# A change to a kernel

A Trainium2 kernel in raw Bass. Each change is traced through the code before it is run; then its result is given, and at the end why.

## The inputs

From the reference program:

~~~python
D_MODEL = 1024
BATCH = 1
SEQ = 1024
DEPTH = 1
DEC_BATCH = 8
DEC_SEQ = 4
PAST_LEN = 512
PAGE_SIZE = 128
SSM_WIDTH = D_MODEL // 2
SSM_GROUP = 16
N_SSM_GROUPS = SSM_WIDTH // SSM_GROUP
SSM_STATE = 64
N_HEADS = 8
HEAD_DIM = 64
ATTN_WIDTH = N_HEADS * HEAD_DIM
N_IDX_HEADS = 8
IDX_DIM = 64
TOPK_MAX = 256
Q_BLOCK = 128
N_BUCKETS = 32
MAX_DISTANCE = 128
D_FF = 4 * D_MODEL
EPS = 1e-6
IN_SPLITS = (SSM_WIDTH, ATTN_WIDTH, ATTN_WIDTH, ATTN_WIDTH, N_IDX_HEADS * IDX_DIM, IDX_DIM, N_IDX_HEADS, D_MODEL, D_MODEL)
D_IN = SSM_WIDTH + 3 * ATTN_WIDTH + N_IDX_HEADS * IDX_DIM + IDX_DIM + N_IDX_HEADS + 2 * D_MODEL
kernel_name = 'hybrid_s5_dsa_gated_decode_step'
~~~

The reference program's inputs, by name, type and shape:

~~~text
x_prompt: float32 [1, 1024, 1024]
x_sample: float32 [8, 4, 1024]
cache_k: float32 [1, 40, 128, 8, 64]
cache_v: float32 [1, 40, 128, 8, 64]
cache_kidx: float32 [1, 40, 128, 64]
state_ssm_re: float32 [1, 8, 32, 64]
state_ssm_im: float32 [1, 8, 32, 64]
page_table: int32 [8, 4]
rel_bias: float32 [32, 8]
norm1_g: float32 [1, 1024]
w_in: float32 [1, 1024, 4680]
q_norm_g: float32 [1, 64]
k_norm_g: float32 [1, 64]
ssm_a_re: float32 [1, 32, 64]
ssm_a_im: float32 [1, 32, 64]
ssm_log_dt: float32 [1, 32]
ssm_b_re: float32 [1, 32, 64, 16]
ssm_b_im: float32 [1, 32, 64, 16]
ssm_c_re: float32 [1, 32, 16, 64]
ssm_c_im: float32 [1, 32, 16, 64]
ssm_d: float32 [1, 512]
w_glu: float32 [1, 512, 512]
w_ssm_out: float32 [1, 512, 1024]
w_attn_out: float32 [1, 512, 1024]
w_o: float32 [1, 1024, 1024]
norm2_g: float32 [1, 1024]
w_up: float32 [1, 1024, 4096]
w_down: float32 [1, 4096, 1024]
~~~

## The kernel

This version passes the check below. Parts that the changes do not touch are left out, as marked.

~~~python
import math
from contextlib import ExitStack
import numpy as np
import concourse.bass as bass
from concourse import mybir
P = 128
D = 1024
KD = D // P
SEQ = 1024
NB, NS = 8, 4
T = SEQ + NB * NS
NT = SEQ // P + 1
H, HD = 8, 64
AW = H * HD
# ... lines 15 to 29 left out
TH = T // 3
# ... lines 31 to 50 left out
def own(i):
    return slice(0, P) if i < NT - 1 else slice(P - NB * NS, P)
# ... lines 53 to 66 left out
def hybrid_kernel(nc, a, outs):
# ... lines 68 to 70 left out
    def sem(name):
        return nc.alloc_semaphore(name=name)
# ... lines 73 to 89 left out
    def view_r(name, off, *dims):
        n = int(np.prod(dims))
        x = nc.alloc_sbuf_tensor_at(name, [P, n], F32R, offset=ARENA_AT + 4 * off)
        return shaped(x[:, :], dims)
    def f32(x):
        return x.bitcast(F32)
    def split_mm(out, lhs, rhs, start, stop, more=False):
        nc.tensor.matmul(out, lhs[0], rhs[0], start=start, stop=False, skip_group_check=more)
        nc.tensor.matmul(out, lhs[0], rhs[1], start=False, stop=False, skip_group_check=more)
        return nc.tensor.matmul(out, lhs[1], rhs[0], start=False, stop=stop, skip_group_check=more)
    def scratch(name, shape):
        return nc.dram_tensor(name, shape, F32, kind="Internal").ap()
    u_dram = scratch("u_dram", [AW, L, UC])
# ... lines 103 to 124 left out
    hT = (view_r("h_hi", 2200, KD, T), view_r("h_lo", 10648, KD, T))
    WC = 256
    w_raw = [view(19096 + 4096 * q, KD, WC) for q in range(2)]
    w_low = [view_r(f"w_lo{q}", 19096 + 4096 * q, KD, WC) for q in range(2)]
    w_high = [view_r(f"w_hi{q}", 21144 + 4096 * q, KD, WC) for q in range(2)]
# ... lines 130 to 245 left out
    with nc.Block() as block:
# ... lines 247 to 253 left out
        root_done = sem("s1_root")
# ... lines 255 to 399 left out
        def _(pool):
# ... lines 401 to 412 left out
            for n in range(2 * NT):
                i, k4 = divmod(n, 2)
                at_ = (slice(None), slice(4 * k4, 4 * k4 + 4), slice(i * P, i * P + tw(i)))
# ... lines 416 to 424 left out
        def _(act):
# ... lines 426 to 430 left out
            def root(i):
                act.wait_ge(mean_done, i + 1)
                n = tw(i)
                nc.scalar.activation(rstd[0:n, i:i + 1], rstd[0:n, i:i + 1], ACT.Sqrt).then_inc(root_done, 1)
# ... lines 435 to 439 left out
            def u_out(k):
# ... lines 441 to 446 left out
                if part == 2:
                    smp = bank[:, cn * L:TH].rearrange("p (b t) -> p t b", t=NS)
# ... lines 449 to 499 left out
            for n in range(3):
                act.wait_ge(mm_done, n + 1)
                cols = slice(TH * n, TH * (n + 1))
                bank = psum[:, (4 + n) % 6, 0:TH]
# ... lines 504 to 514 left out
            for n in range(12):
                m, t3 = divmod(n, 3)
# ... lines 517 to 520 left out
                nc.scalar.activation(qiT[:, m, TH * t3:TH * (t3 + 1)], psum[:, (7 + n) % 6, 0:TH], ACT.Copy).then_inc(ev_done, 1)
# ... lines 522 to 575 left out
        def _(dve):
# ... lines 577 to 587 left out
            def scale(i):
                n = tw(i)
                dve.wait_ge(root_done, i + 1)
# ... lines 591 to 744 left out
            for z in range(2):
                q = slice(32 * z, 32 * z + GI)
# ... lines 747 to 750 left out
            def select_weights():
                dve.wait_ge(wcol_in, 16 * BG * H)
                for g in range(NG):
                    for b in range(BG):
                        rb = slice(HR * b, HR * (b + 1))
# ... lines 756 to 777 left out
        def _(pe):
            mm, tr = nc.tensor.matmul, nc.tensor.transpose
# ... lines 780 to 790 left out
            def project_u(n):
# ... lines 792 to 798 left out
                for k in range(KD):
                    last = split_mm(psum[:, 2 + n % 4, 0:TH], w_parts(m // 2, k, P * (m % 2), P * (m % 2 + 1)),
                                    h_parts(k, TH * part, TH * (part + 1)), k == 0, k == KD - 1)
# ... lines 802 to 823 left out
            def bias_rows(h):
                if h >= 2:
                    pe.wait_ge(bias_ev, h - 1)
                mm(psum[:, 6 + h % 2, 0:3 * P], relbb[0:NBUCK, h, :], onehot[0:NBUCK, :],
# ... lines 828 to 830 left out
            def project(n):
                c = 2 if n < 3 else 3 + (n - 3) // 6
                m, t3 = (0, n) if n < 3 else ((n - 3) // 3 % 2, (n - 3) % 3)
# ... lines 834 to 837 left out
                for k in range(KD):
                    last = split_mm(psum[:, (4 + n) % 6, 0:TH], w_parts(c, k, P * m, P * (m + 1)),
                                    h_parts(k, TH * t3, TH * (t3 + 1)), k == 0, k == KD - 1)
# ... lines 841 to 868 left out
            for n in range(0, G // 4, 2):
                if n >= 4:
                    pe.wait_ge(kern_ev, n - 2)
                for q in range(4):
                    for r in range(2):
                        for z in range(2):
                            half = slice(64 * z, 64 * z + 64)
                            last = mm(psum[0:GI, (n + z) % 4, q * P:(q + 1) * P], Bb[half, r, 4 * (n // 2) + q, :],
# ... lines 877 to 879 left out
            def project_v(n, k):
                if n >= 1 and k == 0:
                    pe.wait_ge(v_out, n)
                last = split_mm(psum[:, 6, 0:WC], h_parts(k, tok0(n), tok0(n) + P), w_parts(5, k, 0, WC),
# ... lines 884 to 893 left out
            def prompt_units(p):
# ... lines 895 to 899 left out
                for n0 in range(0, nk_, 512):
                    n1 = min(nk_, n0 + 512)
                    for odd in range(2):
                        half = slice(64 * odd, 64 * odd + 64)
                        last = mm(psum[:, 2 * ((u + odd) % 3) + n0 // 512, 0:n1 - n0], qiT[half, h // 2, i * P:(i + 1) * P],
# ... lines 905 to 915 left out
            def sample_units():
# ... lines 917 to 919 left out
                for g in range(NG):
                    half = slice(HD * g, HD * (g + 1))
                    place = 2 * ((2 * SAMPLE + g) % 3)
                    for s_ in range(BG):
                        mm(psum[HR * s_:HR * (s_ + 1), place, :], qiS[half, BG * g + s_].rearrange("p h t -> p (h t)"),
                           kbT[s_][half, :], start=True, stop=True, tile_position=(HD * g, HR * s_))
                    for s_ in range(BG):
                        at_ = SEQ + NS * (BG * g + s_)
                        last = mm(psum[HR * s_:HR * (s_ + 1), place + 1, 0:NS],
                                  qiS[half, BG * g + s_].rearrange("p h t -> p (h t)"), kiT[half, at_:at_ + NS],
                                  start=True, stop=True, tile_position=(HD * g, HR * s_))
                    last.then_inc(unit_mm, 1)
            def sample_sums():
                pe.wait_ge(sel_done, NB)
                pe.wait_ge(relu_done, 2 * SAMPLE + 2)
                for g in range(NG):
                    for n0, n1 in ((0, PAST), (PAST, LS)):
                        last = mm(psum[0:NB * NS, SUMS + n0 // PAST, 0:n1 - n0], wsel[:, g, :], Rb[g][:, n0:n1],
                                  start=(g == 0), stop=(g == NG - 1))
                last.then_inc(sacc_done, 1)
            for pair in range(PAIRS):
                if pair == SAMPLE:
                    sample_units()
                else:
                    prompt_units(2 * pair if pair < SAMPLE else 2 * pair - 2)
                if pair == PAIRS - 1:
                    sample_sums()
                for n, k in V_OF_PAIR[pair]:
                    project_v(n, k)
                if pair in PAGE_OF_PAIR:
                    pages_T(PAGE_OF_PAIR[pair])
    nc.clear_and_free_semaphores([
        *x_in, par_loaded, g1_in, ident_done, zeroed, sq_done, mean_done, root_done, x_scaled,
        xT_done, sc_done, h_hi_done, h_lo_done, par_T, c_T, c_ev, dt_done, act_par, par_ready, u_mm, u_ev, u_st,
        tabs, kern_mm, kern_ev, kern_st, bt_T, *bt_ev, relb_done, bias_mm, bias_ev, *bias_st, dve_chain,
        pt_in, *pg_in, wi_st, v_mm, v_out, *v_st,
        wcol_in, ki_st, mm_done, ev_done, kw_T, kw_ev, wsc_done, qiS_done, unit_mm, relu_done, acc_done, pT_done, pT_ev,
        sacc_done, sel_done])
    nc.all_engine_barrier()
    st_in = view(45304 + WC, 2, P)
    Uy = view(36568, G, YC)
    M = view(40952, G, P)
    turn = view(36568, 2, GP, NC)
    turn_t = [view(o, GP * (NC // 2)) for o in (40664, 41688)]
# ... lines 964 to 969 stand in the diff
    gst = view(45048, 2, TH)
    y2 = view(32344, 4, T)
    so = view(31640, 4 * P)
    Yt = view(45860, 4, L, YC)
    Tb = view(36856, H, 2 * P)
    qT = view(39832, 4, T)
    kT = view(44056, 4, T)
    ys_raw = view(2200, 4, T)
    ysG = (view_r("ys_hi", 6424, 4, T), view_r("ys_lo", 2200, 4, T))
    masks = view(50600, 2 * (SC_WORDS // 4)).bitcast(BF16)
    WIDE = NT - 3
    wide_masks = view(50600 + sc_off[WIDE] // 2, (keys_of(WIDE) + keys_of(WIDE + 1)) // 2)
    NTK = NT - FIRST
    bits = [small(NTK) for _ in range(2)]
    keep_b, thr_b = (x.bitcast(I32) for x in bits)
    thr_f = bits[1]
    cnt = small(NTK)
    kvec = small(NTK)
    need = small(NTK)
    allow = small(NTK)
    allow2 = small(NTK)
    nudge = small(NTK)
    ONE_ULP = 2.0 ** -24 * (1 + 2.0 ** -12)
    ACT_TILES = (3, 6, 7)
    ALONE = 3
    H4 = WC // HD
    msq = small(2, H4)
    tb_in = sem("tb_in")
    def mask_of(i):
        return masks[0:tw(i), sc_off[i]:sc_off[i] + keys_of(i)]
    def counting(i):
        return all_scores[0:tw(i), 0:keys_of(i)] if i >= WIDE else wide_masks[0:tw(i), 0:keys_of(i)]
    def rounds_by_v(n):
        return ALONE + max(0, (n - 1) // 2)
    def rounds_by_gate(j):
        if j < 6:
            return ALONE + 4 + (2 * j) // 3
        if j < 27:
            return SCAN_AT + (j - 6) // 2
        return min(32, SCAN_AT + 10 + (4 * (j - 27)) // 5)
    def skew(h, rows_, cols):
# ... lines 1011 to 1017 stand in the diff
    V0 = [n if n < VA else I0 + 1 + n - VA for n in range(NT)]
    G0 = I0 + 1 + NT - VA
    Y0 = G0 + len(GJ)
    Q0 = Y0 + len(VSETS)
    L0 = Q0 + len(QJ)
    BANKS = 6
    SCAN_AT = 11
    def k_stores(n, slot):
        return len([m for m in range(2 * NT, n) if m % 3 == slot])
    with nc.Block() as block:
        mm_done = sem("s3_mm")
        out_done = sem("s3_out")
        m_zero = sem("s3_m_zero")
        m_in = sem("s3_m_in")
        uy_in = sem("s3_uy_in")
        st_loaded = sem("s3_st_loaded")
        pool_chain = sem("s3_pool_chain")
        turned = sem("s3_turned")
        scanned = sem("s3_scanned")
        v_st = [sem("s3_v_st0"), sem("s3_v_st1")]
        g_st = [sem("s3_g_st0"), sem("s3_g_st1")]
        ys_st = [sem("s3_ys_st0"), sem("s3_ys_st1")]
        yt_in = [sem(f"s3_yt_in{m}") for m in range(4)]
        gelu_done = sem("s3_gelu")
        state_T = sem("s3_state_T")
        so_done = sem("s3_so")
        so_st = sem("s3_so_st")
        masked = sem("s3_masked")
        thr_done = sem("s3_thr")
        act_counted = sem("s3_act_counted")
        dve_chain = sem("s3_dve_chain")
        sq_done = sem("s3_sq")
        mean_done = sem("s3_mean")
        root_done = sem("s3_root")
        bank_free = sem("s3_bank_free")
        nrm_done = sem("s3_nrm")
        T_done = sem("s3_T")
# ... lines 1055 to 1060 stand in the diff
        def _(sp):
            for n in range(NT):
                sp.wait_ge(out_done, V0[n] + 1)
                sp.dma_start(rows(nv, n)[:, WC:2 * WC], vst[own(n), n % 2, :]).then_inc(v_st[n % 2], 16)
                if n == VA - 1:
                    sp.wait_ge(v_st[1], 16)
                    for r, name in enumerate(("state_ssm_re", "state_ssm_im")):
                        sp.dma_start(st_in[:, r, :], a[name].rearrange("l b (g h) s -> (l b g) (h s)", h=2)).then_inc(st_loaded, 16)
            load_w(sp, 8)
            for n, (c, m, t3) in enumerate(GJ):
                if n % 6 == 5:
                    sp.wait_ge(mm_done, G0 + n + 1)
                    load_w(sp, 9 + c)
                sp.wait_ge(out_done, G0 + n + 1)
                sp.dma_start(gate_dram[2 * c + m, :, TH * t3:TH * (t3 + 1)], gst[:, n % 2, :]).then_inc(g_st[n % 2], 16)
                t = n - len(GJ) + L + 5
                if t == 0:
                    sp.wait_ge(m_zero, 1)
                if 0 <= t < L:
                    b = L - 1 - t
                    sp.dma_start(M[GI * b:GI * (b + 1), :, GI * t:P],
                                 kern_dram[:, :, 0:P - GI * t]).then_inc(m_in, 16)
                    sp.dma_start(Uy[GI * t:GI * (t + 1), :, :],
                                 u_dram.rearrange("(g i) t c -> t i g c", i=GI)[L - 1 - t][:, :, 0:YC]).then_inc(uy_in, 16)
            for z in range(2):
                gs = slice(G // 2 * z, G // 2 * (z + 1))
                sp.wait_ge(out_done, Y0 + (6, len(VSETS))[z])
                for t in range(L):
                    sp.dma_start(ys_dram.rearrange("g o t c -> t o g c")[t][:, gs],
                                 Uy[GI * t:GI * (t + 1), gs, :]).then_inc(ys_st[z], 16)
            sp.wait_ge(so_done, 1)
            for r in range(2):
                sp.dma_start((sre_p, sim_p)[r].rearrange("l b (g h) s -> (l b g) (h s)", h=2),
# ... lines 1094 to 1104 left out
            sp.dma_start(wglu, a["w_glu"].rearrange("l (k p) e -> p (l k) e", p=P)).then_inc(wglu_in, 16)
            for n, (which, c, i) in enumerate(QJ):
# ... lines 1107 to 1109 left out
                if which:
                    sp.wait_ge(nrm_done, n + 1)
                    sp.dma_start(rows(nk, i)[:, WC * c:WC * (c + 1)], nrm[own(i), n % 3, :]).then_inc(k_st[n % 3], 16)
# ... lines 1113 to 1116 left out
            for q in range(3):
                sp.wait_ge(k_st[q], 16 * k_stores(len(QJ), q))
        @block.gpsimd
        def _(pool):
            tt = nc.gpsimd.tensor_tensor
# ... lines 1122 to 1128 left out
            pool.wait_ge(out_done, I0 + 1)
            start = [S[:, r, :, NC + 1:NC + 1 + NB] for r in range(2)]
            late = [S[:, r, :, NC + 2 + NB:SC] for r in range(2)]
            a4 = [aps4[:, r, :].unsqueeze(2).broadcast_to([P, GP, NB]) for r in range(2)]
            t1, t2 = (x[:, 0:GP * NB].rearrange("p (g b) -> p g b", b=NB) for x in turn_t)
            for r, (x, y, op) in enumerate(((start[0], start[1], ALU.subtract), (start[1], start[0], ALU.add))):
                link(tt(t1, a4[0], x, ALU.mult))
                link(tt(t2, a4[1], y, ALU.mult))
                link(tt(t1, t1, t2, op))
                link(tt(ends[:, r].rearrange("p b g -> p g b"), t1, late[r], ALU.add))
            link(pool.memset(turn[:, 0, :, 0:1], 1.0))
            link(pool.memset(turn[:, 1, :, 0:1], 0.0))
            for k in range(7):
                if k == 6:
                    split_low(pool, 8)
                lo = 1 << k
                n = lo - 1
                link(pool.tensor_copy(turn[:, :, :, lo], phase[:, :, k, :]))
                if not n:
                    continue
                er, ei = (phase[:, r, k, :].unsqueeze(2).broadcast_to([P, GP, n]) for r in range(2))
                fr, fi = (turn[:, r, :, 1:lo] for r in range(2))
                t1, t2 = (x[:, 0:GP * n].rearrange("p (g c) -> p g c", c=n) for x in turn_t)
                link(tt(t1, fr, er, ALU.mult))
                link(tt(t2, fi, ei, ALU.mult))
                link(tt(turn[:, 0, :, lo + 1:2 * lo], t1, t2, ALU.subtract))
                link(tt(t1, fr, ei, ALU.mult))
                link(tt(t2, fi, er, ALU.mult))
                link(tt(turn[:, 1, :, lo + 1:2 * lo], t1, t2, ALU.add))
            pool.memset(mark, 0.0).then_inc(turned, 1)
            for n in range(9, 13):
                split_low(pool, n)
            pool.wait_ge(scanned, 1)
# ... lines 1162 to 1167 stand in the diff
            def count_until(r_end):
                while counted[0] < r_end:
                    act.wait_ge(thr_done, counted[0] + 1)
                    for i in ACT_TILES:
                        j = i - FIRST
                        nc.scalar.activation(mask_of(i), scores(i), ACT.Sign, bias=thr_f[:, j:j + 1], scale=-1.0,
                                             accum_out=cnt[:, j:j + 1]).then_inc(act_counted, 1)
                    counted[0] += 1
            def take_v(n):
                act.wait_ge(mm_done, V0[n] + 1)
                if n >= 2:
                    act.wait_ge(v_st[n % 2], 16 * (n // 2))
                nc.scalar.activation(vst[own(n), n % 2, :], psum[own(n), V0[n] % BANKS, 0:WC], ACT.Copy).then_inc(out_done, 1)
            split_high(act, 7)
            for n in range(VA):
                take_v(n)
            for n, (half, g0, cnt_) in enumerate(VSETS):
                act.wait_ge(mm_done, S0 + n + 1)
                for r in range(2):
                    ins = nc.scalar.activation(S[64 * half:64 * half + 64, r, g0:g0 + cnt_, 1:SC],
                                               psum[64 * r:64 * r + 64, (S0 + n) % BANKS, 0:cnt_ * UC]
                                               .rearrange("p (g c) -> p g c", c=UC), ACT.Copy)
                ins.then_inc(out_done, 1)
            act.wait_ge(mm_done, I0 + 1)
            act.wait_ge(out_done, I0)
            for r in range(2):
                ins = nc.scalar.activation(S[:, r, :, NC + 1:NC + 1 + NB].rearrange("p g b -> p b g"),
                                           psum[:, I0 % BANKS, r * P:(r + 1) * P].rearrange("p (b g) -> p b g", g=GP), ACT.Copy)
            ins.then_inc(out_done, 1)
            for n in range(VA, NT):
                count_until(rounds_by_v(n))
                take_v(n)
            for b in range(2):
                act.wait_ge(v_st[b], 16 * len(range(b, NT, 2)))
            split_high(act, 8)
            for j, (c, m, t3) in enumerate(GJ):
                n = G0 + j
                count_until(rounds_by_gate(j))
                act.wait_ge(mm_done, n + 1)
                if j >= 2:
                    act.wait_ge(g_st[j % 2], 16 * (j // 2))
                nc.scalar.activation(gst[:, j % 2, :], psum[:, n % BANKS, 0:TH], ACT.Sigmoid).then_inc(out_done, 1)
                if j % 6 == 1 and c:
                    split_high(act, 8 + c)
            for s_, (half, g0, cnt_) in enumerate(VSETS):
                n = Y0 + s_
                act.wait_ge(mm_done, n + 1)
                nc.scalar.activation(Uy.rearrange("p (g h) c -> p h g c", h=2)[:, half, g0:g0 + cnt_, :],
                                     psum[:, n % BANKS, 0:cnt_ * YC].rearrange("p (g c) -> p g c", c=YC),
                                     ACT.Copy).then_inc(out_done, 1)
            act.wait_ge(state_T, 1)
            nc.scalar.activation(so[0:GP, 0:2 * P], psum[0:GP, 6, 0:2 * P], ACT.Copy)
            nc.scalar.activation(so[:, 2 * P:4 * P], psum[:, 6, 2 * P:4 * P], ACT.Copy).then_inc(so_done, 1)
            def root(n):
                r = own(QJ[n][2])
                act.wait_ge(mean_done, n + 1)
                nc.scalar.activation(msq[r, n % 2, :], msq[r, n % 2, :], ACT.Sqrt).then_inc(root_done, 1)
            def evac_T(n):
                which, c, i = QJ[n]
                act.wait_ge(T_done, n + 1)
# ... lines 1228 to 1233 stand in the diff
                    act.wait_ge(mean_done, n - 1)
                nc.scalar.activation(sqb[own(i), n % 2, :], psum[own(i), (Q0 + n) % BANKS, 0:WC], ACT.Square).then_inc(sq_done, 1)
                if n % NT == 1:
                    if 16 + n // NT < len(CHUNKS):
                        split_high(act, 16 + n // NT)
                root(n)
                if n == 2:
                    for z in range(2):
                        act.wait_ge(ys_st[z], 16 * L)
                if n in (2 * NT, 2 * NT + 6):
                    for mm_ in range(n // (2 * NT + 6) * 2, n // (2 * NT + 6) * 2 + 2):
                        act.wait_ge(yt_in[mm_], 16)
                        nc.scalar.activation(y2[:, mm_, 0:SEQ].rearrange("p (c t) -> p t c", t=L), Yt[:, mm_, :, 0:NC],
# ... lines 1247 to 1258 stand in the diff
                nc.scalar.activation(sgl[:, j % 2, :], psum[:, n % BANKS, 0:TH], ACT.Sigmoid).then_inc(sig_done, 1)
        @block.tensor
        def _(pe):
            mm, tr = nc.tensor.matmul, nc.tensor.transpose
            def bank_of(n):
                if n >= BANKS:
                    p_ = n - BANKS
                    if p_ < Q0:
                        pe.wait_ge(out_done, p_ + 1)
                    elif p_ < L0:
                        pe.wait_ge(bank_free, p_ - Q0 + 1)
                    else:
                        pe.wait_ge(sig_done, p_ - L0 + 1)
                return psum[:, n % BANKS, :]
            def by_tokens(n, c, i):
                out = bank_of(n)
                if i == 0:
                    pe.wait_ge(w_lo_done, c + 1)
                for k in range(KD):
                    last = split_mm(out[:, 0:WC], h_parts(k, tok0(i), tok0(i) + P), w_parts(c, k, 0, WC), k == 0, k == KD - 1)
                last.then_inc(mm_done, 1)
            def transposes(n):
                i = QJ[n][2]
                r, w = own(i), tw(i)
                pe.wait_ge(nrm_done, n + 1)
                if n >= 2:
                    pe.wait_ge(T_ev, n - 1)
                else:
                    pe.wait_ge(so_done, 1)
                for m in range(2):
                    last = tr(psum[:, 6 + n % 2, m * P:m * P + w], nrm[r, n % 3, m * P:(m + 1) * P], ident[r, r])
                last.then_inc(T_done, 1)
# ... lines 1291 to 1293 left out
            for s_, (half, g0, cnt_) in enumerate(VSETS):
                out = bank_of(S0 + s_)
                for q in range(cnt_):
                    last = mm(out[:, q * UC:(q + 1) * UC],
# ... lines 1298 to 1304 left out
            last.then_inc(mm_done, 1)
            for n in range(VA, NT):
                by_tokens(V0[n], 6, n)
            for j, (c, m, t3) in enumerate(GJ):
                out = bank_of(G0 + j)
                if j % 6 == 0:
                    pe.wait_ge(w_lo_done, 7 + c + 1)
                for k in range(KD):
                    last = split_mm(out[:, 0:TH], w_parts(7 + c, k, P * m, P * (m + 1)),
                                    h_parts(k, TH * t3, TH * (t3 + 1)), k == 0, k == KD - 1)
                last.then_inc(mm_done, 1)
            pe.wait_ge(scanned, 1)
            pe.wait_ge(m_in, 16 * L)
            pe.wait_ge(uy_in, 16 * L)
            for s_ in range(0, len(VSETS), 2):
                _, g0, cnt_ = VSETS[s_]
                outs = [bank_of(Y0 + s_ + z) for z in range(2)]
                for q in range(cnt_):
                    for z in range(2):
                        g = 2 * (g0 + q) + z
                        mm(outs[z][:, q * YC:(q + 1) * YC], M[:, g, :], Uy[:, g, :], start=True, stop=False)
                    for r in range(2):
                        for z in range(2):
                            rs = slice(64 * z, 64 * z + 64)
                            last = mm(outs[z][:, q * YC:(q + 1) * YC], Ct[rs, r, g0 + q, 1:L + 1, :], S[rs, r, g0 + q, 0:YC],
                                      start=False, stop=(r == 1))
                            if q == cnt_ - 1 and r == 1:
                                last.then_inc(mm_done, 1)
            for r in range(2):
                tr(psum[0:GP, 6, r * P:(r + 1) * P], finp[:, r, :], ident)
                last = tr(psum[:, 6, (2 + r) * P:(3 + r) * P], ends[:, r].rearrange("p b g -> p (b g)"), ident)
            last.then_inc(state_T, 1)
            for n, (which, c, i) in enumerate(QJ):
# ... lines 1338 to 1353 stand in the diff
            chain = [0]
            def link(ins):
                chain[0] += 1
                ins.then_inc(dve_chain, 1)
                dve.wait_ge(dve_chain, chain[0])
            base_p = psum[:, 7, 0:NTK].bitcast(I32)
            allow_p = psum[:, 7, 16:16 + NTK]
            r8_p = psum[:, 7, 32:32 + GP]
            tiles = list(range(FIRST, NT))
            link(v.memset(cnt, 0.0))
            link(v.memset(kvec, float(TOPK)))
            link(v.memset(kvec[:, NTK - 1:NTK], float(TOPKS)))
            for j, i in enumerate(tiles):
                k_ = TOPK if i < NT - 1 else TOPKS
                v.memset(allow[:, j:j + 1], float(keys_of(i) - k_))
                link(v.memset(allow2[:, j:j + 1], float(keys_of(i) - (2 * k_ if i in ACT_TILES else k_))))
            link(v.tensor_copy(allow_p, allow2))
            link(v.tensor_copy(r8_p, r8))
            def count(op, of):
                for j, i in enumerate(tiles):
                    if i in of:
                        ins = v.tensor_scalar(mask_of(i), scores(i), thr_f[0:tw(i), j:j + 1], None, op, ALU.add,
                                              accum_out=cnt[0:tw(i), j:j + 1])
                return ins
            def frame(z):
                pairs = slice(GP // 2 * z, GP // 2 * (z + 1))
                return [S[:, r, pairs, 1:1 + NC] for r in range(2)] + [turn[:, r, pairs, :] for r in range(2)]
            ta, tb, tc, td = rot
            def into_real(z):
                sr, si, cr, ci = frame(z)
                v.tensor_tensor(ta, cr, sr, ALU.mult)
                link(v.tensor_tensor(tb, ci, si, ALU.mult))
                link(v.tensor_tensor(ta, ta, tb, ALU.add))
# ... lines 1387 to 1437 left out
            past = slice(0, NTK - 1)
# ... lines 1439 to 1448 left out
                link(v.tensor_tensor_scan(c, m_, m_, 0.0, ALU.add, ALU.max))
                link(v.scalar_tensor_tensor(m_, c, need[0:w, j:j + 1], m_, ALU.is_le, ALU.mult))
                link(v.scalar_tensor_tensor(m_, s_, thr_f[0:w, j:j + 1], m_, ALU.is_le, ALU.subtract))
                if i < NT - 1:
                    link(v.tensor_scalar(m_, m_, -HIDE, None, ALU.mult))
            v.memset(mark, 0.0).then_inc(masked, 1)
            def stat(n):
                r = own(QJ[n][2])
                ms = msq[r, n % 2, :]
                dve.wait_ge(sq_done, n + 1)
                if n >= 2:
                    dve.wait_ge(bank_free, n - 1)
                link(v.tensor_reduce(ms, sqb[r, n % 2, :].rearrange("p (h d) -> p h d", d=HD), AX.X, ALU.add))
                link(v.tensor_scalar(ms, ms, 1.0 / HD, EPS, ALU.mult, ALU.add))
                v.reciprocal(ms, ms).then_inc(mean_done, 1)
            def apply(n):
                which, c, i = QJ[n]
                r = own(i)
                w = tw(i)
                dve.wait_ge(root_done, n + 1)
                if n >= 3:
                    dve.wait_ge(T_done, n - 2)
                    if k_stores(n, n % 3):
                        dve.wait_ge(k_st[n % 3], 16 * k_stores(n, n % 3))
                out = nrm[r, n % 3, :].rearrange("p (h d) -> p h d", d=HD)
                v.tensor_tensor(out, psum[r, (Q0 + n) % BANKS, 0:WC].rearrange("p (h d) -> p h d", d=HD),
                                msq[r, n % 2, :].unsqueeze(2).broadcast_to([w, H4, HD]), ALU.mult).then_inc(bank_free, 1)
                dve.wait_ge(bank_free, n + 1)
                g = (qg, kg)[which]
                v.tensor_tensor(out, out, g[r, :].unsqueeze(1).broadcast_to([w, H4, HD]), ALU.mult).then_inc(nrm_done, 1)
            for n in range(len(QJ)):
                stat(n)
                if n:
# ... lines 1482 to 1494 stand in the diff
    vnew = [view(31640 + AW * b, AW) for b in range(5)]
    Pb = view(34712, 2, SEQ)
    PTs = [view(o + 512 * n, 4, P) for o in (32664, 21144) for n in range(4)]
    inv_b = [view(o, H, HD) for o in (25240, 25752)]
    inv_T = [view(o, 4, P) for o in (26264, 26776)]
    Kp = [view(o, NPG, AW) for o in (19096, 6424, 14872, 21144, 27544, 39832, 19096, 21144)]
    Vp = [view(o, NPG, AW) for o in (23192, 8472, 16920, 25240, 29592, 41880, 23192, 25240)]
    Qbd = view(48280, NB, 4, H * NS)
    TbS = view(49304, P + NS)
    eselb = view(49436, P).bitcast(BF16).rearrange("p (b h t) -> p b h t", h=H, t=NS)
    rsum = small(NT - 1, H)
    nmax = small(2)
    nmax2 = small(2, 2)
    k_in = [sem(f"k_in{q}") for q in range(NB)]
    v_in = [sem(f"v_in{q}") for q in range(NB)]
    PAIRS = [(i, m) for i in range(NT - 1) for m in range(4)]
    NPAIR = len(PAIRS)
    WIDE_ROWS = 4
    U_WIDE = 4 * WIDE_ROWS
    ON_ACT, ON_DVE = 0, 1
    groups = []
    p_groups = []
    inv_group = {}
    for u, (i, m) in enumerate(PAIRS):
        p_groups.append([])
        for hh in range(2):
            for b0 in range(0, i + 1, 4):
                eng = hh if i < WIDE_ROWS else (ON_ACT if b0 else ON_DVE)
                p_groups[u].append(len(groups))
                groups.append((u, hh, b0, min(4, i + 1 - b0), eng))
        if i and m == (1 if i < WIDE_ROWS else 0):
            inv_group[i - 1] = len(groups)
# ... lines 1527 to 1567 left out
    with nc.Block() as block:
# ... lines 1569 to 1596 left out
        def _(pool):
# ... lines 1598 to 1601 left out
            for m in range(4):
                for half in range(2):
                    rs, h = slice(64 * half, 64 * half + 64), 2 * m + half
# ... lines 1605 to 1607 left out
        def _(pe):
            mm, tr = nc.tensor.matmul, nc.tensor.transpose
# ... lines 1610 to 1620 left out
            def products(u, n0, last_span):
                i, m = PAIRS[u]
                n1 = min(keys_of(i), n0 + 512)
                for hh in range(2):
                    rs = slice(64 * hh, 64 * hh + 64)
                    ins = mm(psum[:, row_bank(u, hh) + n0 // 512, 0:n1 - n0], qT[rs, m, i * P:(i + 1) * P], kT[rs, m, n0:n1],
# ... lines 1627 to 1629 left out
            def logits(u):
# ... lines 1631 to 1635 left out
                if i < FIRST:
                    for hh in range(2):
                        mm(psum[:, row_bank(u, hh), i * P:(i + 1) * P], identb, trib, start=False,
                           stop=True).then_inc(qk_done, 1)
            def bank_free(g):
# ... lines 1641 to 1646 left out
            def turn_p(u, n):
# ... lines 1648 to 1650 left out
                bank_free(g)
# ... lines 1652 to 1654 left out
            def values(u, j0, j1):
# ... lines 1656 to 1666 left out
                for j in range(j0, j1):
                    for hh in range(2):
                        h = 2 * m + hh
                        g = [g for g in p_groups[u] if groups[g][1] == hh][j // 4]
                        last = mm(psum[64 * hh:64 * hh + 64, values_bank(i), m * P:(m + 1) * P],
# ... lines 1672 to 1675 left out
            def inverses(i):
                g = inv_group[i]
                bank_free(g)
# ... lines 1679 to 1833 left out
    o_sb = view(36264, AW)
# ... lines 1835 to 1838 left out
    wbh = [view_r(f"wb_hi{q}", o, 2, 4, P) for q, o in enumerate((37800, 40792))]
    wbl = [view_r(f"wb_lo{q}", o, 2, 4, P) for q, o in enumerate((36776, 41816))]
# ... lines 1841 to 1847 left out
    def own_rows(y, g, half):
        cols = slice(SEQ + NS * BG * g, SEQ + NS * BG * (g + 1))
# ... lines 1850 to 1854 left out
    with nc.Block() as block:
# ... lines 1856 to 1895 left out
        def _(pe):
            mm, tr = nc.tensor.matmul, nc.tensor.transpose
# ... lines 1898 to 1906 left out
            def logits(g):
                if g:
                    pe.wait_ge(exp_done, g)
                for n0, n1 in ((0, 512), (512, LS)):
                    mm(psum[:, 2 + n0 // 512, 0:n1 - n0], eselb[0:HR, BG * g:BG * (g + 1)].rearrange("p b h t -> p (b h t)"),
# ... lines 1912 to 1914 left out
                for n0, n1 in ((0, 512), (512, LS)):
                    for m in range(4):
                        for b in range(BG):
                            last = mm(psum[HR * b:HR * (b + 1), 2 + n0 // 512, 0:n1 - n0], Qbd[:, BG * g + b, m, :],
# ... lines 1919 to 1928 left out
            def values(g):
# ... lines 1930 to 1935 left out
                for j in range(NPG):
                    for b in range(BG):
                        mm(psum[HR * b:HR * (b + 1), 7, :], PTb[:, j, HR * b:HR * (b + 1)], Vp[BG * g + b][:, j, :],
                           start=(j == 0), stop=False, tile_position=(0, HR * b))
                for b in range(BG):
                    last = mm(psum[HR * b:HR * (b + 1), 7, :], PTb[0:NS, NPG, HR * b:HR * (b + 1)],
# ... lines 1942 to 2079 left out
    mixT = (view_r("mix_hi", 19800, KD, T), view_r("mix_lo", 28248, KD, T))
    gates = view(42840, 2, 2, T)
    prod = view(47064, 2, 2, TH)
    mix = view(48472, 2, TH)
# ... lines 2084 to 2086 left out
    woh = [view_r(f"wo_hi{q}", o, KD, WQ) for q, o in enumerate((38744, 40792))]
    wol = [view_r(f"wo_lo{q}", o, KD, WQ) for q, o in enumerate((36696, 42840))]
# ... lines 2089 to 2096 left out
    def wo_half(z):
        return slice(KD // 2 * z, KD // 2 * (z + 1))
    MJ = [(m, t3) for m in range(KD) for t3 in range(3)]
# ... lines 2100 to 2120 left out
    def mixing_tensor(pe):
        for n, (m, t3) in enumerate(MJ):
            if t3 == 0:
# ... lines 2124 to 2126 left out
            cols = slice(TH * t3, TH * (t3 + 1))
            for r, y in enumerate((ysG, yaT)):
                for k in range(4):
                    last = split_mm(psum[:, 2 * (n % 4) + r, 0:TH], (wbh[m % 2][:, r, k, :], wbl[m % 2][:, r, k, :]),
                                    (y[0][:, k, cols], y[1][:, k, cols]), k == 0, k == 3)
            last.then_inc(m8_mm, 1)
    def mixing_scalar(act):
# ... lines 2134 to 2139 left out
        for n, (m, t3) in enumerate(MJ):
            act.wait_ge(mix_done, n + 1)
            nc.scalar.activation(mixT[0][:, m, TH * t3:TH * (t3 + 1)], mix[:, n % 2, :], ACT.Copy).then_inc(m8_hi, 1)
            if t3 == 2 and m + 2 < KD:
                split_w(m + 2)
            if (m, t3) == (KD - 1, 0):
# ... lines 2146 to 2149 left out
    def mixing_gpsimd(pool):
# ... lines 2151 to 2154 left out
        for n, (m, t3) in enumerate(MJ):
            cols = slice(TH * t3, TH * (t3 + 1))
# ... lines 2157 to 2159 left out
            if t3 == 2 and m + 2 < KD:
                split_w(m + 2)
            if (m, t3) == (KD - 1, 0):
# ... lines 2163 to 2166 left out
    def mixing_vector(dve):
        v = nc.vector
        for n, (m, t3) in enumerate(MJ):
            cols = slice(TH * t3, TH * (t3 + 1))
            dve.wait_ge(m8_mm, n + 1)
            dve.wait_ge(g_in[m % 2], 32 * (m // 2 + 1))
            for r in range(2):
                if n >= 2:
                    dve.wait_ge(mix_done, n - 1)
                ins = v.tensor_tensor(prod[:, n % 2, r, :], psum[:, 2 * (n % 4) + r, 0:TH], gates[:, m % 2, r, cols],
# ... lines 2177 to 2202 left out
    bh = [view_r(f"b_hi{j}", at, KH, TF) for j, at in enumerate(B_AT)]
    bl = [view_r(f"b_lo{j}", at + KH * TF, KH, TF) for j, at in enumerate(B_AT)]
    t2raw = view(B_AT[T4] + KH * TF, KH, TF)
    halves = (slice(0, TQ), slice(TQ, TF))
# ... lines 2207 to 2219 left out
    ua = {at: (view_r(f"ua_hi{at}", at, KH, P), view_r(f"ua_lo{at}", at + KH * P, KH, P)) for at in sorted({*E_AT, *R_AT})}
# ... lines 2221 to 2269 left out
    dah = [view_r(f"da_hi{q}", o, 2, EH) for q, o in enumerate(S_AT)]
    dal = [view_r(f"da_lo{q}", o + 2 * EH, 2, EH) for q, o in enumerate(S_AT)]
    dbh = [view_r(f"db_hi{q}", o + 4 * EH, 2, TF) for q, o in enumerate(S_AT)]
    dbl = [view_r(f"db_lo{q}", o + 4 * EH + 2 * TF, 2, TF) for q, o in enumerate(S_AT)]
# ... lines 2274 to 2301 left out
    with nc.Block() as block:
        mm_done = sem("s9_mm")
        T_done = sem("s9_T")
        T_ev = sem("s9_T_ev")
# ... lines 2306 to 2311 left out
        root_done = sem("s9_root")
# ... lines 2313 to 2361 left out
        def _(sp):
            w_o = a["w_o"].rearrange("l (k p) e -> p (l k) e", p=P)
            def store_x1(n):
                c, q, z = OJ[n]
                sp.wait_ge(x1_done, n + 1)
                at_ = (slice(None), 2 * c + z, slice(TQ * q, TQ * (q + 1)))
# ... lines 2368 to 2377 left out
            def load_raw_d(d):
                for j, (k0, e0) in enumerate(((0, 0), (1, 0), (0, 1), (1, 1))):
                    cols = slice(EH * e0, EH * (e0 + 1))
# ... lines 2381 to 2403 left out
            for i in range(16):
# ... lines 2405 to 2407 left out
                if 0 <= n < 9:
                    sp.wait_ge(T_done, n + 1)
# ... lines 2410 to 2490 left out
            for n in range(20):
                e, t0, w, wp = piece(n)
                cols = slice(EH * e, EH * (e + 1))
# ... lines 2494 to 2506 left out
        def _(pe):
            def residual(n):
                c, g = divmod(n, 3)
                if n:
                    pe.wait_ge(T_ev, n)
# ... lines 2512 to 2517 left out
                last.then_inc(T_done, 1)
            def unit(n):
# ... lines 2520 to 2524 left out
                for k in range(KD):
# ... lines 2526 to 2529 left out
                    f, cols = slice(P * z, P * (z + 1)), slice(TQ * q, TQ * (q + 1))
                    last = split_mm(psum[:, n % 4, 0:TQ], (woh[c % 2][:, k, f], wol[c % 2][:, k, f]),
# ... lines 2532 to 2538 left out
            def up(n):
# ... lines 2540 to 2569 left out
                for u in range(2):
                    for k in range(KH):
                        cols = slice(TQ * u, TQ * (u + 1))
                        last = split_mm(psum[:, 2 * b + u, 0:TQ], (s[0][:, k, :], s[1][:, k, :]),
# ... lines 2574 to 2576 left out
            def down(n, mt):
# ... lines 2578 to 2592 left out
                f = slice(P * mt, P * (mt + 1))
                for u in range(2):
                    cols = slice(TQ * u, TQ * (u + 1))
                    for k in range(2):
                        last = split_mm(psum[:, 2 * mt + u, 0:TQ], (dah[j][:, k, f], dal[j][:, k, f]),
# ... lines 2598 to 2658 left out
        def _(act):
            def residual(n):
                c, g = divmod(n, 3)
                w = min(XG, T - XG * g)
                act.wait_ge(T_done, n + 1)
                for z in range(2):
                    ins = nc.scalar.activation(xT[:, 2 * c + z, XG * g:XG * g + w], psum[:, 4 + z, 0:w], ACT.Copy)
                ins.then_inc(T_ev, 1)
# ... lines 2667 to 2674 left out
            def root(q):
                act.wait_ge(mean_done, q + 1)
                x = rs[:, TQ * q:TQ * (q + 1)]
                nc.scalar.activation(x, x, ACT.Sqrt).then_inc(root_done, 1)
# ... lines 2679 to 2684 left out
            def high_b(j, src, cols=slice(0, TF)):
# ... lines 2686 to 2866 left out
        def _(pool):
            tt = nc.gpsimd.tensor_tensor
            def add_square(n):
# ... lines 2870 to 2875 left out
                tt(acc[:, q, :], acc[:, q, :], sqr[:, added_before(n) % 2, :], ALU.add).then_inc(acc_done, 1)
            def split_wo(c):
                for z in range(2):
                    pool.wait_ge(wo_hi_done, 2 * c + z + 1)
                    tt(wol[c % 2][:, wo_half(z)], wo[:, wo_half(z)], f32(woh[c % 2][:, wo_half(z)]),
                       ALU.subtract).then_inc(wo_lo_done, 1)
            def low_u(n):
                pool.wait_ge(ua_hi, high_count(n))
                tt(slot_u(n)[1], src_u(n), f32(slot_u(n)[0]), ALU.subtract).then_inc(ua_lo, 1)
            def low_d(n):
                pool.wait_ge(da_hi, n + 1)
                tt(dal[n % SLOTS], src_d(n), f32(dah[n % SLOTS]), ALU.subtract).then_inc(da_lo, 1)
            def sums_d(d, which):
# ... lines 2889 to 2891 left out
                if which == 1:
                    for j in (2, 3):
                        pool.wait_ge(raw_d_in[j], 16 * (d + 1))
                    tt(s_d[0], w21, w22, ALU.add).then_inc(sd_done, 1)
                    pool.wait_ge(sd_done, 4 * d + 1)
                    pool.wait_ge(raw_d_in[0], 16 * (d + 1))
                    tt(s_d[1], s_d[0], w11, ALU.subtract).then_inc(sd_done, 1)
                if which == 3:
                    if d:
                        pool.wait_ge(da_lo, 7 * d)
                    tt(s_d[2], w11, w21, ALU.subtract).then_inc(sd_done, 1)
                if which == 4:
                    pool.wait_ge(da_lo, 7 * d + 4)
                    tt(s_d[3], w12, s_d[1], ALU.subtract).then_inc(sd_done, 1)
# ... lines 2906 to 2932 left out
            for mt in range(4):
                pool.wait_ge(drained, 4 * (ND - 5) + mt + 1)
                tt(CA[Z][:, mt, :], CA[Z][:, mt, :], U2a[:, mt, :], ALU.add).then_inc(z_added, 1)
        @block.vector
        def _(dve):
# ... lines 2938 to 2943 left out
            def add(n):
                c, q, z = OJ[n]
                dve.wait_ge(mm_done, n + 1)
                dve.wait_ge(T_ev, 3 * c + (0, 1, 2, 2)[q] + 1)
# ... lines 2948 to 2954 left out
            def scale(q, part=range(KD)):
                dve.wait_ge(root_done, q + 1)
# ... lines 2957 to 3198 left out
~~~

## The check

Each version is built for the chip and then run in the instruction-level simulator with its race detector on. The run must end, and the outputs must be finite and agree with the reference within bounds. A version can fail by a data race, a semaphore race, a deadlock, NaN or inf, wrong values, a read of memory that it has not written, or a refusal by the build. The simulator fills memory that was never written with NaN and refuses most reads of bytes that still belong to an earlier tile. The race detector takes semaphore waits and drains, with what follows from them, as order. Queue order serves between TensorE's matmuls and transposes, except in the row-tile case below; on another engine it does not order a compute instruction's write after an earlier compute instruction's read, whatever the distance. It also counts as data races, when nothing orders them, two engines on one PSUM bank and 32-partition quadrant, reads included; two matmuls from different row tiles of one tiling mode into one bank and quadrant; and two Pool instructions in which different Q7 cores both read or both write the same 16 partitions, the cores being counted from each operand's start partition. A wait on an engine's compute instruction covers its earlier compute instructions. Most reads of SBUF or PSUM bytes last written under another tensor's name are refused, padding included.

## Change 1, to the kernel above

~~~diff
--- before.py
+++ after.py
@@ -964,6 +964,11 @@
     rot = [view(40664 + GP // 2 * NC * n, GP // 2, NC) for n in range(4)]
     vst = view(45304, 2, WC)
     wglu = view(27288, 4, AW)
+    wglu_lo = view_r("wglu_lo", 27288, 4, AW)
+    wglu_hi = [view_r(f"wglu_hi{z}", o, 2, AW) for z, o in enumerate((26008, 48280))]
+    y2_at = (23192, 6424, 9240)
+    y2_hi = [view_r(f"y2_hi{t}", o, 4, TH) for t, o in enumerate(y2_at)]
+    y2_lo = [view_r(f"y2_lo{t}", o + 4 * TH, 4, TH) for t, o in enumerate(y2_at)]
     sgl = view(29336, 2, TH)
     nrm = view(30360, 3, WC)
     sqb = view(31128, 2, WC)
@@ -1011,7 +1016,7 @@
         return bass.AP(tensor=bias_dram.tensor, offset=h * P * 3 * P + P - 1, ap=[[3 * P - 1, rows_], [1, cols]])
     GJ = [(c, m, t3) for c in range(8) for m in range(2) for t3 in range(3)]
     QJ = [(which, c, i) for which in range(2) for c in range(2) for i in range(NT)]
-    LJ = [(m, t3) for m in range(4) for t3 in range(3)]
+    LJ = [(m, t3) for t3 in range(3) for m in range(4)]
     VA = 3
     S0 = VA
     I0 = S0 + len(VSETS)
@@ -1055,6 +1060,11 @@
         T_ev = sem("s3_T_ev")
         k_st = [sem(f"s3_k_st{q}") for q in range(3)]
         wglu_in = sem("s3_wglu")
+        wg_hi_done = sem("s3_wg_hi")
+        wg_lo_done = sem("s3_wg_lo")
+        y2_hi_done = sem("s3_y2_hi")
+        y2_lo0_done = sem("s3_y2_lo0")
+        y2_lo_done = sem("s3_y2_lo")
         sig_done = sem("s3_sig")
         glu_done = sem("s3_glu")
         @block.sync
@@ -1162,6 +1172,11 @@
             pool.memset(M, 0.0).then_inc(m_zero, 1)
             for n in range(13, len(CHUNKS)):
                 split_low(pool, n)
+            for z in range(2):
+                pool.wait_ge(wg_hi_done, z + 1)
+                tt(wglu_lo[:, 2 * z:2 * z + 2], wglu[:, 2 * z:2 * z + 2], f32(wglu_hi[z]), ALU.subtract).then_inc(wg_lo_done, 1)
+            pool.wait_ge(y2_hi_done, 1)
+            tt(y2_lo[0], y2[:, :, 0:TH], f32(y2_hi[0]), ALU.subtract).then_inc(y2_lo0_done, 1)
         @block.scalar
         def _(act):
             counted = [ALONE]
@@ -1228,6 +1243,9 @@
                 nc.scalar.activation((qT, kT)[which][:, 2 * c:2 * c + 2, i * P:i * P + tw(i)],
                                      psum[:, 6 + n % 2, 0:2 * P].rearrange("p (m t) -> p m t", t=P)[:, :, 0:tw(i)],
                                      ACT.Copy, scale=1.0 if which else HD ** -0.5).then_inc(T_ev, 1)
+            def high_y2(t):
+                act.wait_ge(gelu_done, 8)
+                nc.scalar.activation(y2_hi[t], y2[:, :, TH * t:TH * (t + 1)], ACT.Copy).then_inc(y2_hi_done, 1)
             for n, (which, c, i) in enumerate(QJ):
                 act.wait_ge(mm_done, Q0 + n + 1)
                 if n >= 2:
@@ -1247,12 +1265,21 @@
                                              ACT.Gelu_apprx_tanh).then_inc(gelu_done, 1)
                         nc.scalar.activation(y2[:, mm_, SEQ:T].rearrange("p (b t) -> p t b", t=NS), Yt[:, mm_, 0:NS, NC + 1:YC],
                                              ACT.Gelu_apprx_tanh).then_inc(gelu_done, 1)
+                if n in (3 * NT + 1, 3 * NT + 3):
+                    z = (n - 3 * NT) // 3
+                    act.wait_ge(wglu_in, 16)
+                    act.wait_ge(gelu_done, 8)
+                    nc.scalar.activation(wglu_hi[z], wglu[:, 2 * z:2 * z + 2], ACT.Copy).then_inc(wg_hi_done, 1)
+                if n == 3 * NT + 5:
+                    high_y2(0)
                 if n >= 3:
                     evac_T(n - 3)
-            for n in range(len(QJ) - 3, len(QJ)):
-                evac_T(n)
+            for t in (1, 2):
+                high_y2(t)
             for j, (m, t3) in enumerate(LJ):
                 n = L0 + j
+                if j < 3:
+                    evac_T(len(QJ) - 3 + j)
                 act.wait_ge(mm_done, n + 1)
                 if j >= 2:
                     act.wait_ge(glu_done, j - 1)
@@ -1338,16 +1365,21 @@
                 by_tokens(Q0 + n, 15 + 2 * which + c, i)
                 if n >= 3:
                     transposes(n - 3)
-            for n in range(len(QJ) - 3, len(QJ)):
-                transposes(n)
-            pe.wait_ge(wglu_in, 16)
-            pe.wait_ge(gelu_done, 8)
+            pe.wait_ge(wg_lo_done, 2)
             for j, (m, t3) in enumerate(LJ):
                 out = bank_of(L0 + j)
+                if m == 0:
+                    if t3 == 0:
+                        pe.wait_ge(y2_lo0_done, 1)
+                    else:
+                        pe.wait_ge(y2_lo_done, t3)
+                f = slice(P * m, P * (m + 1))
                 for k in range(4):
-                    last = mm(out[:, 0:TH], wglu[:, k, m * P:(m + 1) * P], y2[:, k, TH * t3:TH * (t3 + 1)],
-                              start=(k == 0), stop=(k == 3))
+                    last = split_mm(out[:, 0:TH], (wglu_hi[k // 2][:, k % 2, f], wglu_lo[:, k, f]),
+                                    (y2_hi[t3][:, k, :], y2_lo[t3][:, k, :]), k == 0, k == 3)
                 last.then_inc(mm_done, 1)
+                if j < 3:
+                    transposes(len(QJ) - 3 + j)
         @block.vector
         def _(dve):
             v = nc.vector
@@ -1482,13 +1514,17 @@
                     apply(n - 1)
             apply(len(QJ) - 1)
             dve.wait_ge(gelu_done, 8)
+            for t in (1, 2):
+                dve.wait_ge(y2_hi_done, t + 1)
+                v.tensor_tensor(y2_lo[t], y2[:, :, TH * t:TH * (t + 1)], f32(y2_hi[t]), ALU.subtract).then_inc(y2_lo_done, 1)
             for j, (m, t3) in enumerate(LJ):
                 dve.wait_ge(sig_done, j + 1)
                 cols = slice(TH * t3, TH * (t3 + 1))
                 v.tensor_tensor(ys_raw[:, m, cols], y2[:, m, cols], sgl[:, j % 2, :], ALU.mult).then_inc(glu_done, 1)
     spent = [tb_in, mm_done, out_done, m_zero, m_in, uy_in, st_loaded, pool_chain, turned, scanned, *v_st, *g_st, *ys_st,
              *yt_in, gelu_done, state_T, so_done, so_st, masked, thr_done, act_counted, dve_chain, sq_done, mean_done,
-             root_done, bank_free, nrm_done, T_done, T_ev, *k_st, wglu_in, sig_done, glu_done]
+             root_done, bank_free, nrm_done, T_done, T_ev, *k_st, wglu_in, wg_hi_done, wg_lo_done, y2_hi_done, y2_lo0_done, y2_lo_done,
+             sig_done, glu_done]
     ya_raw = view(10648, 4, T)
     yaT = (view_r("ya_hi", 14872, 4, T), view_r("ya_lo", 10648, 4, T))
     vsb = view(27544, NT - 1, AW)
~~~

### Trace

1. The hunks in order.
 - Buffers: adds `wglu_lo` (in place over `wglu`), `wglu_hi[0..1]`, `y2_hi[0..2]` and `y2_lo[0..2]`.
 - `LJ`: turned to t3-outer order.
 - Semaphores: five are added (`wg_hi_done`, `wg_lo_done`, `y2_hi_done`, `y2_lo0_done`, `y2_lo_done`).
 - Pool: splits the low part of `wglu` twice and makes `y2_lo[0]`.
 - ACT: adds `high_y2`, makes the high parts at n = 28, 30 and 32 and after the loop, and moves the last three `evac_T` into the LJ loop.
 - PE: waits on the low parts, uses `split_mm`, and moves the last three `transposes` into the LJ loop.
 - DVE: makes `y2_lo[1]` and `y2_lo[2]`.
 - `spent`: gains the five names.

2. Addresses in words, with NT=9, T=1056, TH=352.
 - `wglu` is 27288..29336, `sgl` 29336..30040, `y2` 32344..36568.
 - `wglu_hi` is 26008..27032 and 48280..49304.
 - `y2_hi[0]` is 23192..24600, with its low part 24600..26008.
 - `y2_hi[1]`/`y2_lo[1]` are 6424..7832..9240. `y2_hi[2]`/`y2_lo[2]` are 9240..10648..12056.
 - The new buffers do not overlap each other, and 6424 is exactly where `ys_raw` (2200..6424) ends.
 - Older holders: `h_hi` 2200..10648, `h_lo` 10648..19096, weight slot 1 (`w_low[1]` 23192..25240, `w_high[1]` 25240..27288), and `Yt` from 45860.

3. Does a write at 23192..27032 hit weights still in use? The QJ chunks are 15, 16, 17, 18, nine units each. Taking slot as chunk parity (the body of `w_parts` is left out), chunk 17 is the last in slot 1, read for n = 18..26. ACT writes `wglu_hi[0]` at n=28, after `act.wait_ge(mm_done, Q0 + n + 1)` with n=28, so units 18..26 are complete. The guard `16 + n // NT < len(CHUNKS)` at n=28 asks for chunk 19; the highest chunk any printed matmul takes is 18, so nothing printed refills slot 1. Pool's earlier reads and writes of slot 1 precede PE through `w_lo_done`, and PE precedes ACT through `mm_done`.

4. Does `y2_hi[1]` or `y2_hi[2]` overwrite h while PE reads it? Both are written after the QJ loop, whose n=35 trip waited for `mm_done` at Q0+36, the last `by_tokens`. DVE's `y2_lo[1]` and `y2_lo[2]` wait for `y2_hi_done` 2 and 3, which follow that. Every h reader in QJ has finished.

5. Does `wglu_hi[1]` at 48280 damage `Yt` or `kT`? `kT` ends at 44056+4224 = 48280, so it only abuts. `Yt` is four slices of 8·YC, with YC = 137 if the slice `NC + 1:YC` is the eight samples: slice 2 is 48052..49148 and slice 3 follows. They are read by the Gelu at n=24. The write at n=30 comes after `act.wait_ge(gelu_done, 8)`, and two increments for each of four slices make 8. The same wait orders ACT's reads of `y2` in `high_y2` after its own writes. Queue order alone would not have sufficed; the wait does.

6. Is `wglu` safe to split in place? ACT waits `wglu_in` 16 and reads slices 0:2 (z = (28−27)//3 = 0), then 2:4 (z = (30−27)//3 = 1). Pool waits `wg_hi_done` z+1 before reading and overwriting the same two slices. For z=0 ACT may still be reading 2:4, which is disjoint from 0:2. PE then reads under the name `wglu_lo`, which Pool wrote in full, after `wg_lo_done` 2. Index check: k=3 gives `wglu_hi[1][:, 1, f]` and `wglu_lo[:, 3, f]`, which match.

7. Can ACT's new wait on `wglu_in` at n=28 hang? SP issues that load before its own QJ loop. `apply(21)` needs `k_st[0]` at 16, stored by SP at n=18 inside that loop, so SP must already be past the load before unit 21 is normalised. ACT cannot wait there on something that it produces later.

8. Semaphore values. `y2_hi_done` is raised only by ACT, in order t = 0, 1, 2: Pool waits 1, DVE waits 2 and 3. `y2_lo_done` is raised only by DVE, to 1 and 2, and PE waits for t3. `y2_lo0_done` is raised only by Pool. No count mixes engines, so no wait can be met by the wrong increment. PE's read of `y2_hi` is ordered through the low part's producer, which waited for it.

9. Run the tail for a cycle. PE at j=0 needs `bank_free` 31, `wg_lo_done` 2 and `y2_lo0_done`. Pool needs ACT's n = 28, 30 and 32, all in the loop. `transposes(33)` then needs `nrm_done` 34 and `T_ev` 32, given by `evac_T(31)` at ACT's n=34. ACT at j=0 runs `evac_T(33)`, waiting `T_done` 34, and PE reaches that without any sigmoid. PE at j=1 needs `bank_free` 32, then `transposes(34)` needs `T_ev` 33 from ACT's n=35. PE at j=2, `transposes(35)`, needs `T_ev` 34, given by ACT at j=0. At j=4 PE wants `y2_lo_done` 1 from DVE, which comes after `apply(35)`. That needs `T_done` 33, which is `transposes(32)` in PE's n=35 trip. At j=5 `bank_free` 36 comes from `apply(35)` too. At j=6 `sig_done` 1 comes from ACT at j=0. At j=2 ACT's `glu_done` 1 comes from DVE after both low parts, whose highs ACT made before LJ. No cycle remains.

10. PSUM: LJ units use banks 0..5, the moved transposes 6 and 7. For j<6 `bank_of` waits for DVE's read, and that follows ACT's Square through `sq_done`. Bank 7 (n=33) is reused by n=35 only after `T_ev` 34. No two engines share a bank unordered.

11. Operand rules: 352 moving columns fit one bank. ACT and Pool write the F32R parts and neither Pool operand is in PSUM. The added Pool instructions all start at partition 0, so each Q7 core keeps to its own lanes. The Trainium skill's PSUM page says that the first matmul of a group clears the written bits and later ones accumulate; `k == 0` sets start only on the first of twelve matmuls, and each bank holds one group.

12. Order change: PE, ACT and DVE all iterate the same `LJ`, and `sgl[:, j % 2]` is guarded by `glu_done` j−1. DVE's product uses `m, cols` from the same tuple, so every (m, t3) block is still written once. Values should come closer to the reference, as hi·hi + hi·lo + lo·hi.

13. Forecast: no fault follows from the printed lines. The riskiest access is the write of `y2_hi[1]` and `y2_hi[2]` over h, closed by the n=35 wait on `mm_done`; next is the slot-1 reuse, which rests on the unseen chunk-to-slot rule. A pass is expected.

Verdict before the run: it passes the check (chance of passing: 85 in 100).

### Result

The version passed the check. It also gave the right result on a Trainium2 chip.

## Why change 1 passed

A near version failed with a semaphore race:

~~~text
SemaphoreRace: DVE (I-8102) increments semaphore 147:s3_y2_lo from 1 to 2 and is not ordered after PE (I-6895)'s wait for it >= 1, which can be met by Pool (I-3573) (incremented it to 1) and also by this update: on hardware the wait may pass after either.
~~~

From that version to this one:

~~~diff
--- before.py
+++ after.py
@@ -1064,4 +1064,5 @@
         wg_lo_done = sem("s3_wg_lo")
         y2_hi_done = sem("s3_y2_hi")
+        y2_lo0_done = sem("s3_y2_lo0")
         y2_lo_done = sem("s3_y2_lo")
         sig_done = sem("s3_sig")
@@ -1176,5 +1177,5 @@
                 tt(wglu_lo[:, 2 * z:2 * z + 2], wglu[:, 2 * z:2 * z + 2], f32(wglu_hi[z]), ALU.subtract).then_inc(wg_lo_done, 1)
             pool.wait_ge(y2_hi_done, 1)
-            tt(y2_lo[0], y2[:, :, 0:TH], f32(y2_hi[0]), ALU.subtract).then_inc(y2_lo_done, 1)
+            tt(y2_lo[0], y2[:, :, 0:TH], f32(y2_hi[0]), ALU.subtract).then_inc(y2_lo0_done, 1)
         @block.scalar
         def _(act):
@@ -1369,5 +1370,8 @@
                 out = bank_of(L0 + j)
                 if m == 0:
-                    pe.wait_ge(y2_lo_done, t3 + 1)
+                    if t3 == 0:
+                        pe.wait_ge(y2_lo0_done, 1)
+                    else:
+                        pe.wait_ge(y2_lo_done, t3)
                 f = slice(P * m, P * (m + 1))
                 for k in range(4):
@@ -1520,5 +1524,5 @@
     spent = [tb_in, mm_done, out_done, m_zero, m_in, uy_in, st_loaded, pool_chain, turned, scanned, *v_st, *g_st, *ys_st,
              *yt_in, gelu_done, state_T, so_done, so_st, masked, thr_done, act_counted, dve_chain, sq_done, mean_done,
-             root_done, bank_free, nrm_done, T_done, T_ev, *k_st, wglu_in, wg_hi_done, wg_lo_done, y2_hi_done, y2_lo_done,
+             root_done, bank_free, nrm_done, T_done, T_ev, *k_st, wglu_in, wg_hi_done, wg_lo_done, y2_hi_done, y2_lo0_done, y2_lo_done,
              sig_done, glu_done]
     ya_raw = view(10648, 4, T)
~~~

The place most easily broken is the handover of the low parts of `y2` to PE, because two engines make them: Pool writes `y2_lo[0]`, DVE writes `y2_lo[1]` and `y2_lo[2]`. In this version Pool's instruction ends `.then_inc(y2_lo0_done, 1)`, and PE takes `pe.wait_ge(y2_lo0_done, 1)` for `t3 == 0` and `pe.wait_ge(y2_lo_done, t3)` otherwise. Each semaphore then has one incrementing engine: `y2_lo0_done` reaches 1 from Pool, `y2_lo_done` reaches 1 and 2 from DVE, in order.

The near version put all three increments on `y2_lo_done`, and PE waited `t3 + 1`. Nothing orders Pool's increment against DVE's: each waits for ACT's high parts, and neither waits for the other. The message says so: PE's wait for `>= 1` "can be met by Pool (I-3573)" and also by DVE (I-8102), which raised the count from 1 to 2 in that run. Had DVE come first, the first LJ units could have read `y2_lo[0]` before Pool finished it. By the message that stale read is possible on a chip; it was not run there.

The deciding rule, that no increment which is not ordered after a wait may be able to meet it in place of the one that it counts, comes from the message. The DMA page of the Trainium skill describes a similar hazard for two DMAs that share one semaphore.

The trace in hindsight. Step 8 decided it: "No count mixes engines, so no wait can be met by the wrong increment" is exactly what the near version lacked. The step checked all three `y2` semaphores by producer.

Recounting the addresses, the QJ trips 28, 30 and 32, `bank_free` 31 and the tail order of step 9 gives the same numbers. Step 12's "Values should come closer to the reference" is unsupported: the old lines multiplied `wglu` and `y2` unsplit, the three products leave out lo·lo, and the pass shows only that the values stay within bounds. Step 11's list of the writers of the F32R parts leaves out DVE, which writes `y2_lo[1]` and `y2_lo[2]`.

Step 3 took the chunk-to-slot rule as parity with the body of `w_parts` left out, and step 5 inferred YC = 137; step 7 also leans on an SP loop that is partly left out. The pass settles these for the simulator: no race over slot 1, over `Yt`, or over `wglu_in`. The right result on the chip agrees.

To carry over. When a change splits the making of one set of buffers between two engines, check that each completion semaphore is incremented by only one of them, or that every increment a wait does not count is ordered after that wait or after the increments it counts, before trusting a consumer's count.
